# A change to a kernel

A Trainium2 kernel in raw Bass. Each change is traced through the code before it is run; then its result is given, and at the end why.

## The inputs

From the reference program:

~~~python
D_MODEL = 1024
BATCH = 1
SEQ = 256
DEPTH = 1
D_MIX = D_MODEL
ATT_HEADS = 8
HEAD_DIM = 64
D_ATT = ATT_HEADS * HEAD_DIM
CONV_GROUPS = 8
D_CONV = D_MIX - D_ATT
CONV_WIDTH = 31
Q_BLOCK = 128
N_EXPERTS = 32
TOP_K = 4
D_FF = 1024
SWIGLU_LIMIT = 7.0
SWIGLU_ALPHA = 1.702
RMS_EPS = 1e-6
LN_EPS = 1e-5
MASK_VALUE = -1e30
D_IN = 3 * D_ATT + ATT_HEADS + 2 * D_CONV
kernel_name = "hybrid_fox_conformer_moe_layer"
_drawn_inputs = setup_inputs
def setup_inputs(seed: int = 0) -> dict:
    key = jax.random.key(seed)
    ks = jax.random.split(key, 20)
    f32 = jnp.float32
    nrm = lambda k, shape, s: jax.random.normal(k, shape, f32) * s
    return {
        "x": nrm(ks[0], (BATCH, SEQ, D_MODEL), 1.0),
        "norm_mix_g": 1.0 + nrm(ks[1], (D_MODEL,), 0.02),
        "w_in": nrm(ks[2], (D_MODEL, D_IN), D_MODEL ** -0.5),
        "b_f": jax.random.uniform(ks[3], (ATT_HEADS,), f32, 1.0, 5.0),
        "b_glu": nrm(ks[4], (2 * D_CONV,), 0.02),
        "w_dw": nrm(ks[5], (CONV_WIDTH, D_CONV), CONV_WIDTH ** -0.5),
        "b_dw": nrm(ks[6], (D_CONV,), 0.02),
        "ln_g": 1.0 + nrm(ks[7], (D_CONV,), 0.02),
        "ln_b": nrm(ks[8], (D_CONV,), 0.02),
        "w_out": nrm(ks[9], (D_MIX, D_MODEL), D_MIX ** -0.5),
        "norm_ffn_g": 1.0 + nrm(ks[10], (D_MODEL,), 0.02),
        "w_router": nrm(ks[11], (D_MODEL, N_EXPERTS), D_MODEL ** -0.5),
        "b_router": nrm(ks[12], (N_EXPERTS,), 0.01),
        "w_gu": nrm(ks[13], (N_EXPERTS, D_MODEL, 2 * D_FF), D_MODEL ** -0.5),
        "b_gu": nrm(ks[14], (N_EXPERTS, 2 * D_FF), 0.02),
        "w_down": nrm(ks[15], (N_EXPERTS, D_FF, D_MODEL), D_FF ** -0.5),
        "b_down": nrm(ks[16], (N_EXPERTS, D_MODEL), 0.02),
        "norm_final_g": 1.0 + nrm(ks[17], (D_MODEL,), 0.02),
    }
def setup_inputs(seed=0):
    import zlib
    import numpy as np
    out = dict(_drawn_inputs(seed))
    spreads = {}
    factors = {'b_gu': 5.555, 'b_down': 6.379, 'norm_final_g': 2.869}
    for name, (base, spread) in spreads.items():
        noise = np.random.default_rng([zlib.crc32(name.encode()), seed]).standard_normal(out[name].shape)
        drawn = base * np.exp(spread * noise) if base else spread * noise
        out[name] = __import__('jax').numpy.asarray(drawn.astype(out[name].dtype))
    for name, factor in factors.items():
        out[name] = (out[name] * factor).astype(out[name].dtype)
    return out
~~~

## The kernel

This version passes the check below. Parts that the changes do not touch are left out, as marked.

~~~python
from contextlib import ExitStack
import concourse.bass as bass
import numpy as np
from concourse import mybir
F32 = mybir.dt.float32
BF16 = mybir.dt.bfloat16
I32 = mybir.dt.int32
U32 = mybir.dt.uint32
ALU = mybir.AluOpType
ACT = mybir.ActivationFunctionType
AX = mybir.AxisListType
P = 128
TOP_K = 4
Q_BLOCK = 128
SWIGLU_LIMIT = 7.0
SWIGLU_ALPHA = 1.702
# ... lines 17 to 24 left out
CAP = 64
def hybrid_layer(nc, x, norm_mix_g, w_in, b_f, b_glu, w_dw, b_dw, ln_g, ln_b, w_out, norm_ffn_g,
# ... lines 27 to 31 left out
    DH = D_ATT // HEADS
    TAPS = w_dw.shape[0]
    E = w_router.shape[1]
# ... lines 35 to 39 left out
    HALF = D // 2
# ... lines 41 to 49 left out
    UP_UNITS, DOWN_UNITS = KB, FB // 2
    UNITS = UP_UNITS + DOWN_UNITS
# ... lines 52 to 55 left out
    SEQUENCE = [(e, u) for e in range(E - 2) for u in range(UNITS)]
    SEQUENCE += [(e, u) for e in (E - 2, E - 1) for u in range(UP_UNITS)]
    SEQUENCE += [(e, u) for e in (E - 2, E - 1) for u in range(UP_UNITS, UNITS)]
    SEQUENCE += [(E, u) for u in range(UNITS)]
    PLACE = {unit_: n for n, unit_ in enumerate(SEQUENCE)}
    SPARE_PLACE, GAIN_PLACE = RING, UNITS * E + UNITS
    FINE_UP_TO, FINE_FROM = UNITS * 6, UNITS * (E - 2)
    def ups_used(e):
        return PLACE[e, UP_UNITS - 1] + 1
    def downs_used(e):
        return PLACE[e, UNITS - 1] + 1
# ... lines 67 to 70 left out
    def load_sizes():
        sizes = [2] * SLOTS + [1, 1]
        while sum(sizes) < len(SEQUENCE):
            n = sum(sizes)
            if FINE_FROM <= n < UNITS * E:
                sizes.append(1 if n >= UNITS * E - 2 else 2)
            elif n < FINE_UP_TO:
                sizes.append(2)
            else:
                sizes.append(UP_GROUP if n % UNITS < UP_UNITS else DOWN_GROUP)
# ... lines 81 to 93 left out
    with ExitStack() as ctx:
        def sb(name, shape, dt):
            return ctx.enter_context(nc.sbuf_tensor(name, shape, dt))
        def sem(name):
            return ctx.enter_context(nc.semaphore(name))
        ring = sb("ring", [P, SLOTS * SLOT], F32)
        main = sb("main", [P, 16 * BLOCK], F32)
        spare = sb("spare", [P, 2 * BLOCK], F32)
# ... lines 102 to 109 left out
        gate_h, sig_h, up_h = (blocks(n) for n in (6, 7, 8))
# ... lines 111 to 145 left out
        bgu_rows = sb("bgu_rows", [P, HALF], F32)
        bgu_wide = spare[:, :]
        assert 4 * E == P
        extra_sel = sb("extra_sel", [P, 2, 2, CAP], F32)
        gates_t = extra_sel[0:E, :, :, :].rearrange("p u h c -> p (u h c)")
        ident = sb("ident", [P, P], F32)
        ident_b = sb("ident_b", [P, P], BF16)
        causal = sb("causal", [P, P], BF16)
        upto = sb("upto", [P, P], BF16)
        ones_b = sb("ones_b", [P, P], BF16)
        mean_w = unit(15)[:, 5 * SEQ - P:5 * SEQ]
        count = sb("count", [P, SEQ], F32)
        cols = sb("cols", [P, 36], F32)
        dw_cols = unit(16)[:, 6 * SEQ:6 * SEQ + CB * TAPS].rearrange("p (c j) -> p c j", c=CB)
# ... lines 160 to 165 stand in the diff
        amax = sb("amax", [P, len(GROUPS), 4], F32)
        asum = sb("asum", [P, len(GROUPS), 4], F32)
        logits = sb("logits", [P, TB, E + 8 - TOP_K], F32)
        others = blocks(9)[:, 0:TB * (E + 8 - TOP_K)].rearrange("p (t e) -> p t e", t=TB)
        top8 = sb("top8", [P, TB, 8], F32)
        weights = sb("weights", [P, TB, E], F32)
        top_s = sb("top_s", [P, 2, TB], F32)
        chosen = sb("chosen", [P, TB, E], F32)
        chosen_b = sb("chosen_b", [P, TB, E], BF16)
        gates = sb("gates", [P, TB, E], F32)
        place = sb("place", [P, TB, E + 1], F32)
        over_f = sb("over_f", [1, 4, E], F32)
        over = sb("over", [1, 2, E], I32)
        over_all = sb("over_all", [1, 1], I32)
        select = sb("select", [P, TB, CAP], BF16)
        weighted = sb("weighted", [P, TB, 2 * CAP], F32)
        resid = ctx.enter_context(nc.psum_tensor("resid", [P, TB, D], F32))
        work = ctx.enter_context(nc.psum_tensor("work", [P, 4, 512], F32))
        GATE_BANK, UP_BANK, TURN_BANK, OUT_BANK = range(4)
        S_BANKS, T_BANK, O_BANK = (2, 3, 1, 2, 1, 2), 3, 0
        def act_bank(n):
            return TURN_BANK if isinstance(n, int) and n < E - 1 else GATE_BANK
        x_in = [sem(f"x_in{t}") for t in range(TB)]
        vecs_in, dw_in, wf_in, bf_in = sem("vecs_in"), sem("dw_in"), sem("wf_in"), sem("bf_in")
        bgu_in, router_in, final_gain_in = sem("bgu_in"), sem("router_in"), sem("final_gain_in")
        bdown_in, decay_in, result_out = sem("bdown_in"), sem("decay_in"), sem("result_out")
        glu_in = [{name: sem(f"{name}_in{half}") for name in PIECES[:2]} for half in range(2)]
        piece_in = {name: sem(f"{name}_in") for name in PIECES[2:]}
        load_full = [sem(f"load_full{s}") for s in range(LOAD_SEMS)]
        units_used, spare_in = sem("units_used"), sem("spare_in")
        BDOWN_EXPERT = 4
        ident_step, ident_ready, consts_step, consts_ready = sem("ident_step"), sem("ident_ready"), sem("consts_step"), sem("consts_ready")
        count_step, count_ready, aug_zeroed = sem("count_step"), sem("count_ready"), sem("aug_zeroed")
        pads_ready = sem("pads_ready")
        x_squared, x_mean, x_root, x_scale, xn_ready = sem("x_squared"), sem("x_mean"), sem("x_root"), sem("x_scale"), sem("xn_ready")
        vecs_turned, cols_ready, xn_turned, xnt_ready, x_added = sem("vecs_turned"), sem("cols_ready"), sem("xn_turned"), sem("xnt_ready"), sem("x_added")
        xnt_acted, resid_opened = sem("xnt_acted"), sem("resid_opened")
        wf_zeroed, f_sum_ready, f_done, f_copied, taps_turned = sem("wf_zeroed"), sem("f_sum_ready"), sem("f_done"), sem("f_copied"), sem("taps_turned")
        proj_done, proj_copied, u_ready = sem("proj_done"), sem("proj_copied"), sem("u_ready")
        taps_started, sum_cleared, tap_done, fg_step, decay_exp, decay_ready = sem("taps_started"), sem("sum_cleared"), sem("tap_done"), sem("fg_step"), sem("decay_exp"), sem("decay_ready")
        mean_done, centred, squared, squares_summed, var_done, var_ready, root_ready = sem("mean_done"), sem("centred"), sem("squared"), sem("squares_summed"), sem("var_done"), sem("var_ready"), sem("root_ready")
        ln_step, normed, swish_sig, conv_ready = sem("ln_step"), sem("normed"), sem("swish_sig"), sem("conv_ready")
        squares_paired = sem("squares_paired")
        scores_done, max_step, max_ready, exp_done, sum_step, probs_ready = sem("scores_done"), sem("max_step"), sem("max_ready"), sem("exp_done"), sem("sum_step"), sem("probs_ready")
        probs_turned, probs_t_ready, att_done, att_copied = sem("probs_turned"), sem("probs_t_ready"), sem("att_done"), sem("att_copied")
        conv_added, h_done, h_copied, h_squared, h_mean, h_root, h_scale = sem("conv_added"), sem("h_done"), sem("h_copied"), sem("h_squared"), sem("h_mean"), sem("h_root"), sem("h_scale")
        h1_copied, h_turned, ht_ready = sem("h1_copied"), sem("h_turned"), sem("ht_ready")
        part_act, part_dve, part_pool, part_last = sem("part_act"), sem("part_dve"), sem("part_pool"), sem("part_last")
        logits_done = sem("logits_done")
        top_step, top_diff, top_exp, gates_ready = sem("top_step"), sem("top_diff"), sem("top_exp"), sem("gates_ready")
        sentinels_ready, logits_scaled, largest_ready, lowest_masked = sem("sentinels_ready"), sem("logits_scaled"), sem("largest_ready"), sem("lowest_masked")
        others_ready, choice_ready, chosen_ready = sem("others_ready"), sem("choice_ready"), sem("chosen_ready")
        places_done, gates_turned, gates_t_ready, place_ready, over_ready = sem("places_done"), sem("gates_turned"), sem("gates_t_ready"), sem("place_ready"), sem("over_ready")
        select_ready, gathered, tok_t_ready = sem("select_ready"), sem("gathered"), sem("tok_t_ready")
        weighted_ready, weighted_turned, scatter_ready = sem("weighted_ready"), sem("weighted_turned"), sem("scatter_ready")
# ... lines 221 to 226 stand in the diff
        FIRST = 2
        OPS = TAPS - FIRST + 2
        BANK_OF = {n: (n - 1) % 4 for n in range(1, 10)} | {10: 1, 11: 0}
        LN_BANK = 2
        HALVES = 2 * TB
        HT_BANKS = ((1, 2), (0, 1))
        LOGITS_BANKS = (3, 2)
        def piece(name):
            return slot_of_piece(name).rearrange("p (k n) -> p k n", k=4 if name.startswith("out") else KB)
        def chunk(s):
            return ring[:, s * SLOT:(s + 1) * SLOT]
# ... lines 238 to 254 left out
        def _(sp):
# ... lines 256 to 263 left out
            for half in range(2):
                for name in PIECES[:2]:
                    c = PIECE_COLS[name] + 256 * half
                    src = w_in[:, c:c + 256].rearrange("(k p) n -> p k n", p=P)
                    sp.dma_start(piece(name)[:, :, 256 * half:256 * half + 256], src).then_inc(glu_in[half][name], 16)
# ... lines 269 to 302 left out
            for k, (first, size) in enumerate(LOADS):
                if first >= UNITS * E:
# ... lines 305 to 307 left out
                if first > SPARE_PLACE:
                    sp.wait_ge(units_used, used_for(first + size - 1))
                elif k in released:
                    for used in released[k]:
                        sp.wait_ge(*used)
# ... lines 313 to 317 left out
            sp.wait_ge(units_used, used_for(GAIN_PLACE))
            sp.dma_start(final_gain, norm_final_g.partition_broadcast(P)).then_inc(final_gain_in, 16)
            def extra(e, r, o):
                sp.wait_ge(units_used, o * UNITS + UNITS * E)
                for k, (first, size) in enumerate(LOADS):
                    if first >= UNITS * E:
                        from_ = weight_rows(e, first - UNITS * E, size)
                        sp.dma_start(ring_rows(first, size, from_.shape[1]), from_).then_inc(load_full[k % LOAD_SEMS], 16)
            extras(sp, extra, experts_over(sp))
            for n in range(HALVES):
                t, half = n // 2, slice(n % 2 * HALF, (n % 2 + 1) * HALF)
                if n < 2:
                    sp.wait_ge(result_ready, n + 1)
                else:
                    sp.wait_ge((last_ready, last_half_ready)[n - 2], 1)
                sp.dma_start(out[0, t * P:(t + 1) * P, half], result[:, t, half]).then_inc(result_out, 16)
            sp.wait_ge(result_out, 16 * HALVES)
        @block.gpsimd
        def _(pool):
            nc.gpsimd.memset(ident[:, :], 0.0).then_inc(ident_step, 1)
# ... lines 338 to 343 stand in the diff
            nc.gpsimd.memset(ones_b[:, :], 1.0).then_inc(consts_ready, 1)
            nc.gpsimd.memset(ident_b[:, :], 0.0).then_inc(consts_step, 1)
            nc.gpsimd.memset(causal[:, :], 0.0).then_inc(consts_step, 1)
            nc.gpsimd.memset(upto[:, :], 1.0).then_inc(consts_step, 1)
            pool.wait_ge(consts_step, 3)
            nc.gpsimd.affine_select(out=ident_b[:, :], in_=ident_b[:, :], compare_op=ALU.not_equal, fill=1.0,
                                    base=0, pattern=[[-1, P]], channel_multiplier=1).then_inc(consts_ready, 1)
            nc.gpsimd.affine_select(out=causal[:, :], in_=causal[:, :], compare_op=ALU.is_ge, fill=MASK_VALUE,
                                    base=0, pattern=[[-1, P]], channel_multiplier=1).then_inc(consts_ready, 1)
            nc.gpsimd.affine_select(out=upto[:, :], in_=upto[:, :], compare_op=ALU.is_ge, fill=0.0,
                                    base=0, pattern=[[1, P]], channel_multiplier=-1).then_inc(consts_ready, 1)
            pool.wait_ge(consts_ready, 5)
# ... lines 356 to 376 left out
            for h in range(2):
                half = slice(h * HALF, (h + 1) * HALF)
                pool.wait_ge(o_gained, h + 1)
                nc.gpsimd.tensor_scalar(result[:, 0, half], result[:, 0, half], stat[:, 10:11], None, ALU.mult).then_inc(result_ready, 1)
        @block.scalar
        def _(act):
# ... lines 383 to 385 left out
            def mean_square(src, junk, into, done):
                nc.scalar.activation(junk, src, ACT.Square, accum_out=into).then_inc(done, 1)
            act.wait_ge(ident_ready, 1)
            nc.scalar.activation(stat[:, 15:16], ident[:, 0:1], ACT.Sqrt)
# ... lines 390 to 395 left out
            nc.scalar.activation(cols[:, :], work[:, 3, 0:36], ACT.Copy).then_inc(cols_ready, 1)
            act.wait_ge(cols_ready, 1)
            act.wait_ge(xn_turned, 2)
            for k in range(4):
                done = nc.scalar.activation(xn_t[:, 4 + k, 0:P], work[:, 1, k * P:(k + 1) * P], ACT.Copy,
                                            scale=cols[:, G_MIX + 4 + k:G_MIX + 5 + k])
            done.then_inc(xnt_acted, 1)
            act.wait_ge(resid_opened, 1)
            for t in range(TB):
                nc.scalar.activation(resid[:, t, :], x_sb[:, t, :], ACT.Copy).then_inc(x_added, 1)
# ... lines 406 to 408 left out
            nc.scalar.activation(f_parts, work[:, 0, 0:SEQ], ACT.Copy).then_inc(f_copied, 1)
            act.wait_ge(taps_turned, 1)
            act.wait_ge(count_ready, 1)
            nc.scalar.activation(dw_cols[:, :, :], work[:, 3, 0:32 * CB].rearrange("p (c j) -> p c j", c=CB)[:, :, 0:TAPS],
                                 ACT.Copy).then_inc(cols_ready, 1)
            act.wait_ge(proj_done, 1)
            act.wait_ge(bf_in, 16)
            nc.scalar.activation(fg[:, 0, :], work[0:HEADS, 0, 0:SEQ], ACT.Identity, bias=bf_col[:, :]).then_inc(proj_copied, 1)
# ... lines 417 to 422 left out
            for c in range(CB):
                act.wait_ge(proj_done, 2 + c)
                nc.scalar.activation(conv_y[:, c, :], work[:, (1 + c) % 4, SEQ:2 * SEQ], ACT.Sigmoid,
                                     bias=cols[:, B_G + c:B_G + c + 1])
                nc.scalar.activation(u_pad[:, c, PAD:PAD + SEQ], work[:, (1 + c) % 4, 0:SEQ], ACT.Identity,
                                     bias=cols[:, B_A + c:B_A + c + 1]).then_inc(proj_copied, 1)
                act.wait_ge(u_ready, c + 1)
                nc.scalar.activation(conv_y[:, c, :], u_pad[:, c, 0:SEQ], ACT.Identity, scale=dw_cols[:, c, 0:1],
                                     bias=cols[:, B_DW + c:B_DW + c + 1]).then_inc(taps_started, 1)
                nc.scalar.activation(conv_odd[:, c, :], u_pad[:, c, 1:1 + SEQ], ACT.Copy, scale=dw_cols[:, c, 1:2]).then_inc(taps_started, 1)
# ... lines 433 to 436 left out
            def split_heads(n):
                dst, first = (q_aug if n < 8 else k_aug), 4 * (n % 2)
                act.wait_ge(proj_done, n)
                for odd in range(2):
                    h = first + odd
                    done = nc.scalar.activation(
                        dst[0:DH, h:h + 3:2, :],
                        work[DH * odd:DH * odd + DH, BANK_OF[n], :].rearrange("p (c t) -> p c t", c=2), ACT.Copy)
                done.then_inc(proj_copied, 1)
# ... lines 446 to 448 left out
            for h in range(2):
                rows = slice(2 * E * h, 2 * E * (h + 1))
                nc.scalar.activation(bgu_rows[rows, :].rearrange("p (j b) -> p j b", b=4),
                                     bgu_wide[rows, :].rearrange("p (j h b) -> p h j b", h=2, b=4)[:, h, :, :], ACT.Copy).then_inc(bgu_ready, 1)
            split_heads(8)
            split_heads(9)
            def copy_values(n):
                act.wait_ge(proj_done, n)
                nc.scalar.activation(v_sb[:, n - 10, :], work[:, BANK_OF[n], :], ACT.Copy).then_inc(proj_copied, 1)
            def exps(g):
# ... lines 459 to 463 left out
                for n in range(len(heads)):
                    done = nc.scalar.activation(probs(g)[:, n * w:(n + 1) * w], work[:, S_BANKS[g], n * w:(n + 1) * w],
                                                ACT.Exp, scale=SCALE, bias=amax[:, g, n:n + 1], accum_out=asum[:, g, n:n + 1])
                done.then_inc(exp_done, 1)
            def copy_output(qb):
                act.wait_ge(att_done, 2 if qb == 0 else len(GROUPS))
                nc.scalar.activation(att_y[:, :, qb * P:(qb + 1) * P], work[:, O_BANK, :].rearrange("p (k t) -> p k t", k=4),
                                     ACT.Copy).then_inc(att_copied, 1)
            exps(0)
            exps(1)
            act.wait_ge(centred, 1)
            nc.scalar.activation(ln_tmp, conv_y, ACT.Square).then_inc(squared, 1)
# ... lines 476 to 481 stand in the diff
                                     bias=cols[:, LN_B + c:LN_B + c + 1]).then_inc(swish_sig, 1)
            copy_values(11)
            exps(2)
            exps(3)
            copy_output(0)
            for g in range(4, len(GROUPS)):
                exps(g)
            def root_h(t):
                act.wait_ge(h_mean, 1 if t == 0 else 3)
                nc.scalar.activation(stat[:, 12 + t:13 + t], stat[:, 10 + t:11 + t], ACT.Sqrt).then_inc(h_root, 1)
            def square_h1(half):
                act.wait_ge(h1_copied, half + 1)
                cut = slice(half * HALF, (half + 1) * HALF)
                mean_square(hn[1][:, cut], squares_junk[1][:, cut], (stat[:, 9:10], stat[:, 0:1])[half],
                            h_squared)
            def cast_first_part(t, cut):
                act.wait_ge(h_scale, t + 1)
                nc.scalar.activation(hn_parts[t][0][:, cut], hn[t][:, cut], ACT.Copy, scale=stat[:, 14 + t:15 + t]).then_inc(part_act, 1)
            def cast_second_part(t, cut, rests):
                act.wait_ge(part_dve, rests)
                nc.scalar.activation(hn_parts[t][1][:, cut], hn[t][:, cut], ACT.Copy).then_inc(part_act, 1)
            whole, halves = slice(0, D), (slice(0, HALF), slice(HALF, D))
# ... lines 504 to 510 left out
            square_h1(0)
            square_h1(1)
            root_h(1)
            cast_first_part(1, halves[0])
            cast_first_part(1, halves[1])
            cast_second_part(1, halves[0], 2)
            cast_second_part(1, halves[1], 3)
            act.wait_ge(top_diff, 1)
            nc.scalar.activation(weights[:, :, :], weights[:, :, :], ACT.Exp).then_inc(top_exp, 1)
            def copy_gates():
                act.wait_ge(gates_turned, 1)
                nc.scalar.activation(gates_t, work[0:E, TURN_BANK, 0:SEQ], ACT.Copy).then_inc(gates_t_ready, 1)
# ... lines 523 to 535 stand in the diff
                    act.wait_ge(scattered, scattered_before)
                nc.scalar.activation(scatter_sb[buffer][0:rows, :], work[0:rows, TURN_BANK, 0:TB * P], ACT.Copy).then_inc(scatter_ready, 1)
            def copy_half(buffer, parity, h, bank=OUT_BANK):
                return nc.scalar.activation(y_sb[buffer][h][parity * CAP:(parity + 1) * CAP, :],
                                            work[h * CAP:(h + 1) * CAP, bank, :], ACT.Copy)
            def copy_results(used, buffer, parity):
                act.wait_ge(units_used, used)
                copy_half(buffer, parity, 0)
                copy_half(buffer, parity, 1).then_inc(y_ready, 1)
            def expert(e):
# ... lines 546 to 552 stand in the diff
                    copy_scatter(pair, pair % 2, P, (pair - 1) * HALVES if pair > 1 else None)
                if e == E - 1:
# ... lines 555 to 561 stand in the diff
            for e in range(E):
                expert(e)
                if e == 2:
                    load_bdown()
                if e == BDOWN_EXPERT - 1:
                    copy_gates()
            nc.scalar.activation(stat[:, 13:14], stat[:, 14:15], ACT.Sqrt)
            act.wait_ge(units_used, E * UNITS)
            copy_half((E - 1) // 2 % 2, (E - 1) % 2, 1, UP_BANK).then_inc(y_last, 1)
            total = experts_over(act)
            extras(act, extra, total)
            nc.scalar.activation(stat[:, 15:16], stat[:, 14:15], ACT.Sqrt).then_inc(o_root, 1)
            for t in range(TB):
                for h in range(2):
                    act.wait_ge(scattered, total * (HALVES * (SEQ // CAP - 1)) + (HALVES * (PAIRS - 1) + 2 * t + h + 1))
                    mean_square(resid[:, t, h * HALF:(h + 1) * HALF], work[:, GATE_BANK + h, :],
# ... lines 578 to 580 left out
                if t == TB - 1:
                    act.wait_ge(o_scale, TB)
                    act.wait_ge(o_gained, HALVES)
                    nc.scalar.activation(result[:, t, HALF:D], result[:, t, HALF:D], ACT.Copy, scale=stat[:, 10 + t:11 + t])\
                        .then_inc(last_half_ready, 1)
        @block.vector
        def _(dve):
            V = nc.vector
            def inv_rms(n, src, mid, into, squared_sem, mean_sem, root_sem, scale_sem, roots_before=0):
                dve.wait_ge(squared_sem, n + 1)
                V.tensor_scalar(mid[0], src, 1.0 / D, RMS_EPS, ALU.mult, ALU.add).then_inc(mean_sem, 1)
# ... lines 592 to 594 left out
            def inv_rms_of_halves(n, squared_before, first, second, partial, mid, into, squared_sem, mean_sem, root_sem, scale_sem,
                                  roots_before=0):
                dve.wait_ge(squared_sem, squared_before + 1)
                V.tensor_scalar(partial, first, 1.0 / D, RMS_EPS, ALU.mult, ALU.add).then_inc(mean_sem, 1)
                dve.wait_ge(mean_sem, squared_before + 1)
                dve.wait_ge(squared_sem, squared_before + 2)
                V.tensor_scalar(mid[0], second, 1.0 / D, partial, ALU.mult, ALU.add).then_inc(mean_sem, 1)
# ... lines 602 to 605 left out
            V.tensor_reduce(f_sum[:, :], ident[:, :].rearrange("p (i h) -> p h i", i=4)[:, 0:HEADS, :], AX.X, ALU.add).then_inc(f_sum_ready, 1)
            for t in range(TB):
                inv_rms(t, stat[:, t:t + 1], (stat[:, 2 + t:3 + t], stat[:, 4 + t:5 + t]), stat[:, 6 + t:7 + t],
                        x_squared, x_mean, x_root, x_scale)
                V.tensor_scalar(xn[:, t, :], x_sb[:, t, :], stat[:, 6 + t:7 + t], None, ALU.mult).then_inc(xn_ready, 1)
            dve.wait_ge(cols_ready, 1)
            for n in (0, 2, 3):
                t, g = n // 2, n % 2
                dve.wait_ge(xn_turned, n + 1)
                V.tensor_tensor(xn_t[:, 4 * g:4 * g + 4, t * P:(t + 1) * P], work[:, n, :].rearrange("p (k t) -> p k t", k=4),
                                cols[:, G_MIX + 4 * g:G_MIX + 4 * g + 4].unsqueeze(2).to_broadcast([P, 4, P]),
                                ALU.mult).then_inc(xnt_ready, 1)
            dve.wait_ge(proj_copied, 1)
            V.scalar_tensor_tensor(fg[:, 1, :], fg[:, 0, :], -1.0, fg[:, 0, :], ALU.mult, ALU.min).then_inc(fg_step, 1)
            dve.wait_ge(decay_exp, 1)
            V.tensor_scalar(fg[:, 3, :], fg[:, 2, :], 1.0, None, ALU.add).then_inc(fg_step, 1)
# ... lines 622 to 625 left out
            V.tensor_tensor_scan(fg[:, 4, :], fg[:, 1, :], fg[:, 5, :], 0.0, ALU.mult, ALU.add).then_inc(fg_step, 1)
            dve.wait_ge(fg_step, 5)
            V.tensor_scalar(fg[:, 2, :], fg[:, 4, :], 1.0 / SCALE, None, ALU.mult).then_inc(decay_ready, 1)
            V.tensor_scalar(fg[:, 3, :], fg[:, 4, :], -1.0 / SCALE, None, ALU.mult).then_inc(decay_ready, 1)
            V.memset(channel_sum, 0.0).then_inc(sum_cleared, 1)
            dve.wait_ge(sum_cleared, 1)
            def glu(c):
                dve.wait_ge(proj_copied, c + 2)
                V.tensor_tensor(u_pad[:, c, PAD:PAD + SEQ], u_pad[:, c, PAD:PAD + SEQ], conv_y[:, c, :], ALU.mult)\
                    .then_inc(u_ready, 1)
                dve.wait_ge(u_ready, c + 1)
            def row_max(g):
# ... lines 638 to 643 left out
                V.tensor_scalar(amax[:, g, 0:len(heads)], amax[:, g, 0:len(heads)], -SCALE, None, ALU.mult)\
                    .then_inc(max_ready, 1)
            glu(0)
            for c in range(CB):
                dve.wait_ge(taps_started, 2 * c + 2)
                for j in range(FIRST, TAPS):
# ... lines 650 to 652 left out
                    V.scalar_tensor_tensor(acc, u_pad[:, c, j:j + SEQ], dw_cols[:, c, j:j + 1], acc, ALU.mult, ALU.add)\
# ... lines 654 to 659 left out
                V.tensor_tensor(conv_y[:, c, :], conv_y[:, c, :], conv_odd[:, c, :], ALU.add).then_inc(tap_done, 1)
                dve.wait_ge(tap_done, c * OPS + OPS - 1)
                V.tensor_tensor(channel_sum, channel_sum, conv_y[:, c, :], ALU.add).then_inc(tap_done, 1)
# ... lines 663 to 666 left out
            def normalise(g):
# ... lines 668 to 674 left out
                V.tensor_tensor(view, view, asum[:, g, 0:n].unsqueeze(2).to_broadcast([P, n, w]), ALU.mult)\
# ... lines 676 to 683 left out
            V.tensor_tensor(ln_tmp[:, 0:2, :], ln_tmp[:, 0:2, :], ln_tmp[:, 2:4, :], ALU.add).then_inc(squares_paired, 1)
            dve.wait_ge(squares_paired, 1)
            V.tensor_tensor(channel_sum, ln_tmp[:, 0, :], ln_tmp[:, 1, :], ALU.add).then_inc(squares_summed, 1)
            normalise(1)
            dve.wait_ge(var_done, 1)
            V.tensor_scalar(ln_s[:, 0, :], work[:, LN_BANK, SEQ:2 * SEQ], LN_EPS, None, ALU.add).then_inc(var_ready, 1)
# ... lines 690 to 692 left out
            for c in range(CB):
                V.scalar_tensor_tensor(conv_y[:, c, :], conv_y[:, c, :], cols[:, LN_G + c:LN_G + c + 1], ln_s[:, 0, :],
                                       ALU.mult, ALU.mult).then_inc(normed, 1)
            copy_turned(0)
            for c in range(CB):
                dve.wait_ge(swish_sig, c + 1)
                V.scalar_tensor_tensor(conv_y[:, c, :], conv_y[:, c, :], cols[:, LN_B + c:LN_B + c + 1], ln_tmp[:, c, :],
                                       ALU.add, ALU.mult).then_inc(conv_ready, 1)
# ... lines 701 to 715 left out
            def copy_h_turned(t, g):
                dve.wait_ge(h_turned, 2 * t + g + 1)
                V.tensor_tensor(h_t[t][:, 4 * g:4 * g + 4, :], work[:, HT_BANKS[t][g], :].rearrange("p (k t) -> p k t", k=4),
                                cols[:, G_FFN + 4 * g:G_FFN + 4 * g + 4].unsqueeze(2).to_broadcast([P, 4, P]),
                                ALU.mult).then_inc(ht_ready, 1)
            def less_first_part(t, cut, casts):
                dve.wait_ge(part_act, casts)
                V.scalar_tensor_tensor(hn[t][:, cut], hn[t][:, cut], stat[:, 14 + t:15 + t], hn_parts[t][0][:, cut],
                                       ALU.mult, ALU.subtract).then_inc(part_dve, 1)
            def third_part(t, cut, casts):
                dve.wait_ge(part_act, casts)
                V.tensor_tensor(hn_parts[t][2][:, cut], hn[t][:, cut], hn_parts[t][1][:, cut], ALU.subtract).then_inc(part_last, 1)
            whole, halves = slice(0, D), (slice(0, HALF), slice(HALF, D))
            def choose():
                for t in range(TB):
                    dve.wait_ge(logits_done, t + 1)
                    V.scalar_tensor_tensor(logits[:, t, 0:E], work[:, LOGITS_BANKS[t], 0:E], stat[:, 14 + t:15 + t], br_row[:, :],
                                           ALU.mult, ALU.add).then_inc(logits_scaled, 1)
# ... lines 734 to 760 left out
            for half in (slice(0, HALF), slice(HALF, D)):
                dve.wait_ge(h_done, 2 + half.start // HALF)
                V.tensor_copy(interleaved(hn[1][:, half]), neighbours(resid[:, 1, half])).then_inc(h1_copied, 1)
            copy_h_turned(1, 0)
            dve.wait_ge(h_squared, 2)
            V.tensor_scalar(stat[:, 1:2], stat[:, 9:10], 1.0 / D, RMS_EPS, ALU.mult, ALU.add).then_inc(h_mean, 1)
            dve.wait_ge(h_mean, 2)
            dve.wait_ge(h_squared, 3)
            V.tensor_scalar(stat[:, 11:12], stat[:, 0:1], 1.0 / D, stat[:, 1:2], ALU.mult, ALU.add).then_inc(h_mean, 1)
# ... lines 770 to 776 left out
            V.tensor_tensor(place[:, :, 0:E], work[:, TURN_BANK, 0:TB * E].rearrange("p (t e) -> p t e", t=TB), chosen[:, :, :],
                            ALU.mult).then_inc(place_ready, 1)
            dve.wait_ge(place_ready, 1)
            def select_tokens(e, r, g):
                dve.wait_ge(gathered, g)
                for t in range(TB):
                    done = V.tensor_scalar(select[:, t, :], count[:, bass.ds(r * CAP, CAP)], place[:, t, bass.ds(e, 1)], None,
                                           ALU.is_equal)
                done.then_inc(select_ready, 1)
            def weigh_tokens(e, r, parity, turned_before):
                if turned_before is not None:
                    dve.wait_ge(weighted_turned, turned_before)
                for t in range(TB):
                    done = V.tensor_scalar(weighted[:, t, parity * CAP:(parity + 1) * CAP], count[:, bass.ds(r * CAP, CAP)],
                                           place[:, t, bass.ds(e, 1)], gates[:, t, bass.ds(e, 1)], ALU.is_equal, ALU.mult)
# ... lines 792 to 810 stand in the diff
            copy_tokens(0)
            dve.wait_ge(top_exp, 1)
            then(V.tensor_tensor(weights[:, :, :], weights[:, :, :], chosen[:, :, :], ALU.mult))
            then(V.reduce_sum(top_s[:, 0, :], weights[:, :, :], AX.X))
            then(V.reciprocal(top_s[:, 1, :], top_s[:, 0, :]))
            V.tensor_tensor(gates[:, :, :], weights[:, :, :], top_s[:, 1, :].unsqueeze(2).to_broadcast([P, TB, E]), ALU.mult)\
                .then_inc(gates_ready, 1)
            dve.wait_ge(gates_ready, 1)
            then(V.tensor_scalar(over_f[:, 0, :], work[0:1, TURN_BANK, TB * E:TB * E + E], float(CAP), None, ALU.is_gt))
            then(V.memset(over_f[:, 3, :], 1.0))
            then(V.tensor_tensor_scan(over_f[:, 1, :], over_f[:, 3, :], over_f[:, 0, :], 0.0, ALU.mult, ALU.add))
            then(V.tensor_tensor(over_f[:, 2, :], over_f[:, 1, :], over_f[:, 0, :], ALU.subtract))
# ... lines 823 to 825 left out
            def expert(e):
# ... lines 827 to 829 left out
                expert_pass(e, ups_used(e))
# ... lines 831 to 834 left out
            def extra(e, r, o):
# ... lines 836 to 838 left out
                for h in range(2):
                    done = V.tensor_copy(extra_sel[:, :, h, :], ident[:, bass.ds(2 * e + 2 * E * h, 2)].unsqueeze(2).to_broadcast([P, 2, CAP]))
                done.then_inc(extra_sel_ready, 1)
                expert_pass(o + E, o * UNITS + ups_used(E))
            dve.wait_ge(units_used, E * UNITS)
            V.tensor_copy(y_sb[(E - 1) // 2 % 2][0][CAP:P, :], work[0:CAP, UP_BANK, :]).then_inc(y_ready, 1)
            extras(dve, extra, experts_over(dve))
            dve.wait_ge(final_gain_in, 16)
            def gained(t, h):
                half = slice(h * HALF, (h + 1) * HALF)
                dve.wait_ge(o_squared, 2 * t + h + 1)
                V.tensor_tensor(result[:, t, half], resid[:, t, half], final_gain[:, half], ALU.mult).then_inc(o_gained, 1)
            for t in range(TB):
                gained(t, 0)
                V.tensor_scalar(stat[:, 4 + t:5 + t], stat[:, 2 * t:2 * t + 1], 1.0 / D, RMS_EPS, ALU.mult, ALU.add).then_inc(o_mean, 1)
                dve.wait_ge(o_mean, 2 * t + 1)
                dve.wait_ge(o_squared, 2 * t + 2)
                V.tensor_scalar(stat[:, 6 + t:7 + t], stat[:, 2 * t + 1:2 * t + 2], 1.0 / D, stat[:, 4 + t:5 + t], ALU.mult, ALU.add)\
# ... lines 857 to 861 left out
                if t == TB - 1:
                    dve.wait_ge(o_gained, 2 * t + 1)
                    V.tensor_scalar(result[:, t, 0:HALF], result[:, t, 0:HALF], stat[:, 10 + t:11 + t], None, ALU.mult).then_inc(last_ready, 1)
        @block.tensor
        def _(pe):
            def mm(out_, lhsT, rhs, start, stop):
                return nc.tensor.matmul(out_, lhsT, rhs, start=start, stop=stop, skip_group_check=True)
            def keep_warm(n, out_):
                for _ in range(n):
                    mm(out_, ident[:, :], ident[:, :], True, True)
            pe.wait_ge(ident_ready, 1)
            def open_resid():
                bits = ident[:, :].bitcast(BF16)
                for t in range(TB):
                    for h in range(2):
                        for half in range(2):
                            at = h * HALF + half * 2 * P
                            last = mm(resid[:, t, at:at + 2 * P], bits[:, 0:P], bits, half == 0, False)
# ... lines 880 to 882 left out
            def turn_normed(n):
                t, g = n // 2, n % 2
                pe.wait_ge(xn_ready, t + 1)
                for j in range(4):
                    last = nc.tensor.transpose(work[:, n, j * P:(j + 1) * P], xn[:, t, (4 * g + j) * P:(4 * g + j + 1) * P], ident[:, :])
                last.then_inc(xn_turned, 1)
            pe.wait_ge(vecs_in, 16 * 6)
            nc.tensor.transpose(work[:, 3, 0:28], vec_rows, ident[0:28, 0:28])
            for b in range(4):
                last = nc.tensor.transpose(work[:, 3, G_FFN + b:G_FFN + KB:4], gain_rows[:, b:4 * P:4], ident[0:2, 0:2])
# ... lines 893 to 911 left out
            for c in range(CB):
                last = nc.tensor.transpose(work[:, 3, 32 * c:32 * c + TAPS], dw_rows[:, c * P:(c + 1) * P], ident[0:TAPS, 0:TAPS])
# ... lines 914 to 954 left out
            def turn(g):
# ... lines 956 to 960 left out
                for b in range(4):
                    last = nc.tensor.transpose(work[:, T_BANK, b * P:(b + 1) * P], probs(g)[:, b * P:(b + 1) * P], ident[:, :])
                last.then_inc(probs_turned, 1)
            def weigh_values(g):
# ... lines 965 to 971 left out
                for h in heads:
                    to = work[DH * (h % 2):DH * (h % 2) + DH, O_BANK, (h // 2) * P:(h // 2 + 1) * P]
                    for s in range(qb + 1):
                        last = mm(to, v_sb[:, s, h * DH:(h + 1) * DH], probs_t[:, g % 2, b * P:(b + 1) * P], s == 0, s == qb)
# ... lines 976 to 1041 left out
            def turn_h(t, g):
# ... lines 1043 to 1049 left out
                for j in range(4):
                    last = nc.tensor.transpose(work[:, HT_BANKS[t][g], j * P:(j + 1) * P], hn[t][:, (4 * g + j) * P:(4 * g + j + 1) * P],
                                               ident[:, :])
# ... lines 1053 to 1074 left out
            def bias(e, banks=(GATE_BANK, UP_BANK)):
                for bank in banks:
                    for h in range(2):
                        row = 2 * E * h + 2 * e + bank
                        mm(work[CAP * h:CAP * (h + 1), bank, :], ident[:, row:row + 1].to_broadcast([P, CAP]), bgu_rows[:, :], True, False)
            pe.wait_ge(bgu_ready, 2)
            bias(0, (GATE_BANK,))
# ... lines 1082 to 1088 left out
            bias(0, (UP_BANK,))
# ... lines 1090 to 1096 left out
            def turn_gates():
                pe.wait_ge(gates_ready, 1)
                pe.wait_ge(over_ready, 1)
                for t in range(TB):
                    last = nc.tensor.transpose(work[0:E, TURN_BANK, t * P:(t + 1) * P], gates[:, t, :], ident[:, :])
# ... lines 1102 to 1111 left out
            def turn_weights():
                for t in range(TB):
                    last = nc.tensor.transpose(work[:, TURN_BANK, t * P:(t + 1) * P], weighted[:, t, :], ident[:, :])
# ... lines 1115 to 1121 left out
            def extra_bias(e, o):
                pe.wait_ge(extra_sel_ready, o + 1)
                for bank in (GATE_BANK, UP_BANK):
                    mm(work[:, bank, :], extra_sel[:, bank, :, :].rearrange("p h c -> p (h c)"), bgu_rows[:, :], True, False)
            def up(g, e, o=None):
                pe.wait_ge(tok_t_ready, g + 1)
                for kb in range(KB):
                    n = PLACE[e, kb]
                    arrived_unit(n, o)
                    for bank in (GATE_BANK, UP_BANK):
                        for h in range(2):
                            w = unit(unit_at(n))[:, bank * D_FF:(bank + 1) * D_FF].rearrange("p (j h b) -> p h j b", h=2, b=4)[:, h, :, :]
                            to = work[CAP * h:CAP * (h + 1), bank, :].rearrange("p (j b) -> p j b", b=4)
                            last = mm(to, tok_t[:, kb, :], w, False, kb == KB - 1)
                    last.then_inc(units_used, 1)
# ... lines 1137 to 1148 stand in the diff
                    arrived_unit(n, o)
                    for b in range(2):
                        f = 2 * u + b
                        lhsT = (last_act_t if is_last else act_t)[:, f % 4, (f // 4) * CAP:(f // 4 + 1) * CAP]
                        row = spare_rows[b] if n == SPARE_PLACE else unit(unit_at(n))[:, b * D:(b + 1) * D]
                        for h in range(2):
                            last = mm(work[CAP * h:CAP * (h + 1), UP_BANK if is_last else OUT_BANK, :], lhsT, row[:, h * HALF:(h + 1) * HALF],
                                      f == 0, f == FB - 1)
                    last.then_inc(units_used, 1)
            def expert(e):
                pair, parity, before = e // 2, e % 2, (e // 2 + 1) % 2
                up(e, e)
# ... lines 1161 to 1170 stand in the diff
                    add_bdown()
                if e > 1:
                    pe.wait_ge(scatter_ready, pair)
                    scatter(before, parity, 0)
                turn_act(e)
                if e > 1:
                    scatter(before, parity, 1)
                if e < E - 2:
                    pe.wait_ge(tok_t_ready, e + 2)
                    down(e, e)
                if parity == 1:
                    pe.wait_ge(weighted_ready, e + 1)
                    turn_weights()
                if e == BDOWN_EXPERT - 1:
                    pe.wait_ge(scatter_ready, pair + 1)
                    turn_gates()
# ... lines 1187 to 1193 stand in the diff
                turn_weights()
                scatter(before, 1, 1)
                down(e - 1, e - 1, between=lambda: turn_act(e))
                down(e, e)
            def gather_first():
                pe.wait_ge(select_ready, 1)
                pe.wait_ge(part_pool, 1)
                pe.wait_ge(part_act, 6)
                for n in range(3 * TB):
                    if n == 3 * TB - 1:
                        pe.wait_ge(part_last, 2)
# ... lines 1205 to 1248 left out
~~~

## The check

Each version is built for the chip and then run in the instruction-level simulator with its race detector on. The run must end, and the outputs must be finite and agree with the reference within bounds. A version can fail by a data race, a semaphore race, a deadlock, NaN or inf, wrong values, a read of memory that it has not written, or a refusal by the build. The simulator fills memory that was never written with NaN and refuses most reads of bytes that still belong to an earlier tile.

## Change 1, to the kernel above

~~~diff
--- before.py
+++ after.py
@@ -160,6 +160,8 @@
         G_MIX, B_A, B_G, B_DW, LN_G, LN_B, G_FFN = 0, 8, 12, 16, 20, 24, 28
         f_sum = sb("f_sum", [P, HEADS], F32)
         bf_col = sb("bf_col", [HEADS, 1], F32)
+        limits = sb("limits", [P, 2], F32)
+        sig_limit = limits[:, 1:2]
         wr_sb = sb("wr_sb", [P, KB, E], F32)
         br_row = sb("br_row", [P, E], F32)
         stat = sb("stat", [P, 16], F32)
@@ -221,6 +223,7 @@
         gate_clamped, up_clamped, sig_ready, glu_ready, act_ready = sem("gate_clamped"), sem("up_clamped"), sem("sig_ready"), sem("glu_ready"), sem("act_ready")
         act_turned, act_t_ready, y_ready, scattered = sem("act_turned"), sem("act_t_ready"), sem("y_ready"), sem("scattered")
         y_last, extra_sel_ready, bgu_ready = sem("y_last"), sem("extra_sel_ready"), sem("bgu_ready")
+        limit_ready = sem("limit_ready")
         o_squared, o_mean, o_root, o_scale, result_ready = sem("o_squared"), sem("o_mean"), sem("o_root"), sem("o_scale"), sem("result_ready")
         o_gained, last_ready = sem("o_gained"), sem("last_ready")
         last_half_ready = sem("last_half_ready")
@@ -338,6 +341,7 @@
             pool.wait_ge(ident_step, 1)
             nc.gpsimd.affine_select(out=ident[:, :], in_=ident[:, :], compare_op=ALU.not_equal, fill=1.0,
                                     base=0, pattern=[[-1, P]], channel_multiplier=1).then_inc(ident_ready, 1)
+            nc.gpsimd.memset(limits[:, 0:1], SWIGLU_LIMIT)
             nc.gpsimd.memset(wf_sb[:, :, :], 0.0).then_inc(wf_zeroed, 1)
             nc.gpsimd.memset(u_pad[:, :, 0:PAD], 0.0).then_inc(pads_ready, 1)
             nc.gpsimd.memset(mean_w[:, :], 1.0 / D_CONV).then_inc(consts_ready, 1)
@@ -476,6 +480,7 @@
             copy_values(10)
             act.wait_ge(var_ready, 1)
             nc.scalar.activation(ln_s[:, 1, :], ln_s[:, 0, :], ACT.Sqrt).then_inc(root_ready, 1)
+            nc.scalar.activation(sig_limit, limits[:, 0:1], ACT.Sigmoid, scale=SWIGLU_ALPHA).then_inc(limit_ready, 1)
             for c in range(CB):
                 act.wait_ge(normed, c + 1)
                 nc.scalar.activation(ln_tmp[:, c, :], conv_y[:, c, :], ACT.Sigmoid,
@@ -523,13 +528,15 @@
             def load_bdown():
                 act.wait_ge(units_used, SPARE_PLACE + 2)
                 act.dma_start(bdown_sb, b_down).then_inc(bdown_in, 16)
-            def gate_sigmoid(n):
-                act.wait_ge(gate_clamped, n + 1)
-                nc.scalar.activation(sig_h, gate_h, ACT.Sigmoid, scale=SWIGLU_ALPHA).then_inc(sig_ready, 1)
+            def gate_sigmoid(used):
+                act.wait_ge(units_used, used)
+                nc.scalar.activation(sig_h, work[:, GATE_BANK, :], ACT.Sigmoid, scale=SWIGLU_ALPHA).then_inc(sig_ready, 1)
             def copy_act(n):
-                act.wait_ge(act_turned, n + 1)
                 to = last_act_flat if isinstance(n, int) and n == E - 1 else act_t_flat
-                nc.scalar.activation(to, work[:, act_bank(n), :], ACT.Copy).then_inc(act_t_ready, 1)
+                for half in range(2):
+                    cut = slice(half * 2 * P, (half + 1) * 2 * P)
+                    act.wait_ge(act_turned, n * 2 + half + 1)
+                    nc.scalar.activation(to[:, cut], work[:, act_bank(n), cut], ACT.Copy).then_inc(act_t_ready, 1)
             def copy_scatter(pair, buffer, rows, scattered_before):
                 act.wait_ge(weighted_turned, pair + 1)
                 if scattered_before is not None:
@@ -546,7 +553,7 @@
                 pair = e // 2
                 if 0 < e < E - 1:
                     copy_results(downs_used(e - 1), (e - 1) // 2 % 2, (e - 1) % 2)
-                gate_sigmoid(e)
+                gate_sigmoid(ups_used(e))
                 if e < E - 1:
                     copy_act(e)
                 if e % 2 == 1:
@@ -555,7 +562,7 @@
                     copy_act(e)
                     copy_results(downs_used(e - 1), (e - 1) // 2 % 2, (e - 1) % 2)
             def extra(e, r, o):
-                gate_sigmoid(o + E)
+                gate_sigmoid(o * UNITS + ups_used(E))
                 copy_act(o + E)
                 copy_scatter(o + PAIRS, 0, CAP, (o + PAIRS) * HALVES)
                 copy_results(o * UNITS + downs_used(E), 0, 0)
@@ -792,19 +799,19 @@
                 done.then_inc(weighted_ready, 1)
             def expert_pass(n, used):
                 dve.wait_ge(units_used, used)
+                V.tensor_scalar(up_h, work[:, UP_BANK, :], SWIGLU_LIMIT, -SWIGLU_LIMIT, ALU.min, ALU.max).then_inc(up_clamped, 1)
+                dve.wait_ge(sig_ready, n + 1)
                 V.tensor_scalar(gate_h, work[:, GATE_BANK, :], SWIGLU_LIMIT, None, ALU.min).then_inc(gate_clamped, 1)
-                V.tensor_scalar(up_h, work[:, UP_BANK, :], SWIGLU_LIMIT, -SWIGLU_LIMIT, ALU.min, ALU.max).then_inc(up_clamped, 1)
                 dve.wait_ge(gate_clamped, n + 1)
-                dve.wait_ge(sig_ready, n + 1)
-                V.tensor_tensor(sig_h, sig_h, gate_h, ALU.mult).then_inc(glu_ready, 1)
+                V.scalar_tensor_tensor(sig_h, sig_h, sig_limit, gate_h, ALU.min, ALU.mult).then_inc(glu_ready, 1)
                 dve.wait_ge(glu_ready, n + 1)
                 dve.wait_ge(up_clamped, n + 1)
-                V.scalar_tensor_tensor(gate_h.rearrange("p (b j) -> p j b", b=4), up_h.rearrange("p (j b) -> p j b", b=4), 1.0,
-                                       sig_h.rearrange("p (j b) -> p j b", b=4), ALU.add, ALU.mult).then_inc(act_ready, 1)
+                V.scalar_tensor_tensor(gate_h, up_h, 1.0, sig_h, ALU.add, ALU.mult).then_inc(act_ready, 1)
             def copy_tokens(g):
                 dve.wait_ge(gathered, g + 1)
                 V.tensor_tensor(tok_t, work[:, OUT_BANK, :].rearrange("p (k c) -> p k c", k=KB),
                                 cols[:, G_FFN:G_FFN + KB].unsqueeze(2).to_broadcast([P, KB, CAP]), ALU.mult).then_inc(tok_t_ready, 1)
+            dve.wait_ge(limit_ready, 1)
             select_tokens(0, 0, 0)
             third_part(1, halves[0], 5)
             third_part(1, halves[1], 6)
@@ -1137,12 +1144,14 @@
             def turn_act(n):
                 pe.wait_ge(act_ready, n + 1)
                 for j in range(4):
-                    last = nc.tensor.transpose(work[:, act_bank(n), j * P:(j + 1) * P], gate_h[:, j * P:(j + 1) * P], ident[:, :])
-                last.then_inc(act_turned, 1)
+                    done = nc.tensor.transpose(work[:, act_bank(n), j * P:(j + 1) * P], gate_h.rearrange("p (j b) -> p b j", b=4)[:, j, :], ident[:, :])
+                    if j % 2 == 1:
+                        done.then_inc(act_turned, 1)
             def down(g, e, o=None, between=None):
-                pe.wait_ge(act_t_ready, g + 1)
                 is_last = e == E - 1
                 for u in range(DOWN_UNITS):
+                    if u % 2 == 0:
+                        pe.wait_ge(act_t_ready, g * 2 + min(u // 2, 1) + 1)
                     if u == DOWN_UNITS // 2 and between is not None:
                         between()
                     n = PLACE[e, UP_UNITS + u]
@@ -1161,10 +1170,10 @@
                 if e > 0:
                     pe.wait_ge(y_ready, e)
                 gather(e + 1)
+                pe.wait_ge(up_clamped, e + 1)
+                bias(e + 1, (UP_BANK,))
                 pe.wait_ge(gate_clamped, e + 1)
                 bias(e + 1, (GATE_BANK,))
-                pe.wait_ge(up_clamped, e + 1)
-                bias(e + 1, (UP_BANK,))
                 if e == 0:
                     pe.wait_ge(over_ready, 1)
                 if e == BDOWN_EXPERT:
@@ -1187,7 +1196,7 @@
             def last_expert(e):
                 pair, before = e // 2, (e // 2 + 1) % 2
                 up(e, e)
-                pe.wait_ge(act_t_ready, e)
+                pe.wait_ge(act_t_ready, 2 * e)
                 pe.wait_ge(scatter_ready, pair)
                 scatter(before, 1, 0)
                 pe.wait_ge(weighted_ready, e + 1)
~~~

### Trace

1. The diff, hunk by hunk:
 - Hunk 1: new SBUF tensor `limits` [P, 2] F32; `sig_limit` names column 1.
 - Hunk 2: new semaphore `limit_ready`.
 - Hunk 3: a Pool memset of `limits[:, 0:1]` to 7.0, with no increment.
 - Hunk 4: an ACT Sigmoid from column 0 into `sig_limit`, incrementing `limit_ready`.
 - Hunk 5: `gate_sigmoid` waits on `units_used` and reads PSUM GATE_BANK; `copy_act` becomes two 256-column halves, each with its own `act_turned` wait and `act_t_ready` increment.
 - Hunks 6 and 7: the callers pass `ups_used(e)` and `o * UNITS + ups_used(E)`.
 - Hunk 8: `expert_pass` clamps up first, waits for `sig_ready`, clamps gate, applies the limit by `min`, and writes `gate_h` unpermuted; DVE waits for `limit_ready`.
 - Hunk 9: `turn_act` reads `gate_h` with stride 4 and increments `act_turned` after j=1 and j=3; `down` waits at even u.
 - Hunk 10: the UP bias now precedes the GATE bias.
 - Hunk 11: `last_expert` waits for `act_t_ready` at `2 * e`.

2. Are the `limits` bytes written before they are read? Pool memsets column 0 before `wf_sb`, `pads_ready` and `mean_w`. ACT reads it only after `act.wait_ge(var_ready, 1)`. That chain passes through work on `mean_w` and on `dw_cols`, but some of the waits are left out. The GPSIMD page of the Trainium skill has each Q7 core taking instructions in order over its own partitions, so the later memset's completion on every core implies this one's. Column 1 is written by ACT, and DVE waits `dve.wait_ge(limit_ready, 1)` before any pass. The two columns do not overlap. The operands are a [P, 1] fp32 scalar and SBUF tensors, all from partition 0. This suspicion closes, apart from the lines not printed.

3. Is the new arithmetic equal? Sigmoid is monotone, so sigmoid(1.702·min(g, 7)) = min(sigmoid(1.702·g), sigmoid(11.914)). `V.scalar_tensor_tensor(sig_h, sig_h, sig_limit, gate_h, ALU.min, ALU.mult)` gives that times the clamped gate. Equal.

4. Does ACT's GATE_BANK read collide or go unordered? At expert 0 the wait is `ups_used(0)` = 8, and `units_used` counts only completed units on PE. ACT reads GATE_BANK while DVE reads UP_BANK: different banks. DVE reads GATE_BANK only after `dve.wait_ge(sig_ready, n + 1)`. PE refills GATE_BANK after `gate_clamped`, and therefore after both reads. UP_BANK is refilled after `up_clamped`. Closed.

5. Can ACT overwrite `sig_h` while DVE still reads the previous pass's copy? `gate_clamped` used to order this. Now, before `gate_sigmoid(e)`, ACT has run `copy_act(e - 1)`, which waits for `act_turned`; PE's turn waits for `act_ready`, DVE's last read of `sig_h`. For e = E-1 the predecessor is `copy_act(E - 2)`, and for the first extra pass `copy_act(E - 1)`. Closed by the `act_ready` wait.

6. Does the new DVE wait on `sig_ready` form a cycle? ACT at e > 0 first runs `copy_results(downs_used(e - 1), ...)`, and PE has issued those downs before `up(e)`. ACT then needs only `ups_used(e)`. PE's `gather(e + 1)` waits for `y_ready`, which comes from that same `copy_results`. After e = 3, `copy_gates` waits on `turn_gates`, which PE runs before `up(4)`. No cycle.

7. Does the `gate_h` layout still match? `w` is read as "p (j h b)", and `to` writes column (j b) on rows CAP·h. The old multiply wrote (b j), so block b held contiguous columns. Now `gate_h.rearrange("p (j b) -> p b j", b=4)[:, j, :]` picks the same b with stride 4. Transposed block b has columns 0..63 for h=0 and 64..127 for h=1. The `down` operand `[:, f % 4, (f // 4) * CAP:...]` therefore means b = f % 4, h = f // 4. The values match.

8. `act_turned` counts: expert 0 gives 1 and 2, expert 15 gives 31 and 32, expert 31 gives 63 and 64. `copy_act` waits for `n * 2 + half + 1`: the same numbers. `act_t_ready` goes to 2 per expert. At `last_expert`, e = 31, the wait is 62, both halves of expert 30. The counts agree.

9. What may PE do while ACT copies half 0? `turn_act` increments after j=1 and goes on to transposes j=2 and 3 in `work[:, act_bank(n), ...]`, the same bank. ACT's `copy_act` is then free to read columns 0:256 of that bank on all partitions. Nothing makes PE wait between j=1 and j=2. The columns are disjoint, but the PSUM page of the Trainium skill says a TensorE write and a ScalarE read in one bank × quadrant at once raise PSUM_COLLISION even at disjoint columns. This is an unordered bank conflict in every expert.

10. Does `down` wait for the half it reads? ACT's half 0 covers columns 0:256, blocks b = 0 and 1; half 1 covers blocks 2 and 3 (P = 128 columns each, as `turn_act` places them). The definitions of `act_t` and `act_t_flat` are left out, but indexing by `f % 4` and by CAP within a block fits only the block order of step 7.
 For expert 0, g = 0, D_FF = 1024, FB = 8, DOWN_UNITS = 4:
 - u=0: waits for `act_t_ready` ≥ 1; f = 0, 1; blocks 0, 1. Covered by half 0.
 - u=1: no wait, since `u % 2 == 0` is false; f = 2, 3; blocks 2, 3. These are half 1, whose increment brings the count to 2.
 - u=2: waits for ≥ 2; f = 4, 5; blocks 0, 1 again.
 - u=3: f = 6, 7; blocks 2, 3, now covered.
 So at u=1 PE's LDWEIGHTS reads `act_t[:, 2, 0:64]` and `act_t[:, 3, 0:64]` with only the first half's copy confirmed. The split treats units 0–1 as using half 0, while f % 4 runs through all four blocks in those two units.

11. Does any other wait order u=1 after half 1? Before `down(e, e)` PE waits for `tok_t_ready`, a DVE increment from `copy_tokens` that depends on the gather, not on ACT's second copy. `arrived_unit` by its name concerns the weight loads; its body is left out. The `units_used` increments are PE's own. In `expert(0)` no `scatter` intervenes, as `if e > 1` is false. ACT's write of half 1 and PE's read at u=1 are thus unordered by the printed waits, beginning with expert 0 and recurring for e < E-2. Only `down(E - 2)` is covered, by the wait for 62.

12. Remaining places: the bias reorder matches the DVE order `up_clamped` then `gate_clamped`. WAR on `act_t` is safe: ACT's later copy waits on a PE turn issued after the previous `down`, and matmuls complete in order.

13. Ranking: the missing wait at u=1 is a read-after-write race between ACT and PE that holds on any schedule as an absence of order. The bank conflict of step 9 is of the same class and is met slightly earlier, at the first `turn_act`. Both point to the race detector at expert 0. If the second copy is late, the result would also be stale or unwritten data, but the unordered access comes first. The forecast is a data race.

Verdict before the run: it fails with a data race (chance of passing: 5 in 100).

### Result

The version failed with a data race.

~~~text
PsumBankConflict: PSUM bank conflict (core 0): Activation READ(work) and the earlier PE WRITE(work) both use PSUM bank 6, partitions 0-31, and nothing orders them: the earlier instruction is PE instruction #487 and engine Activation is only synchronized with PE instructions through #485.
Prior Instruction I-2818 :  PE Matmult out=[dt.float32@work_set+1408:[[2048, 128], [1, 128]]] in=[dt.float32@ident_set:[[128, 128], [1, 128]], dt.float32@main_set+3075:[[8192, 128], [4, 128]]] start_tensor_calc=True stop_tensor_calc=True is_transpose=True tile_size=(128, 128) tile_position=(0, 0)  update:S[act_turned]++1
Current Instruction I-638 : ACT Activation wait:S[act_turned]>=1 out=[dt.float32@main_set+512:[[8192, 128], [1, 256]]] in=[dt.float32@work_set+1024:[[2048, 128], [1, 256]], 0, 1, 0] func=ActivationFunctionType.Copy  update:S[act_t_ready]++1
~~~

## Trying a fix

Step 9 found it: #487 is transpose j=3 (`work` offset 1408, TURN_BANK); I-638, waiting for `act_turned` ≥ 1, knows only j=1, #485. Signal once, after j=3, keeping both copies; step 10's same slip needs `down` to wait for half 1 at u=1.

~~~diff
--- before.py
+++ after.py
@@ -534,7 +534,7 @@
             def copy_act(n):
                 to = last_act_flat if isinstance(n, int) and n == E - 1 else act_t_flat
+                act.wait_ge(act_turned, n + 1)
                 for half in range(2):
                     cut = slice(half * 2 * P, (half + 1) * 2 * P)
-                    act.wait_ge(act_turned, n * 2 + half + 1)
                     nc.scalar.activation(to[:, cut], work[:, act_bank(n), cut], ACT.Copy).then_inc(act_t_ready, 1)
             def copy_scatter(pair, buffer, rows, scattered_before):
@@ -1146,11 +1146,10 @@
                 for j in range(4):
                     done = nc.tensor.transpose(work[:, act_bank(n), j * P:(j + 1) * P], gate_h.rearrange("p (j b) -> p b j", b=4)[:, j, :], ident[:, :])
-                    if j % 2 == 1:
-                        done.then_inc(act_turned, 1)
+                done.then_inc(act_turned, 1)
             def down(g, e, o=None, between=None):
                 is_last = e == E - 1
                 for u in range(DOWN_UNITS):
-                    if u % 2 == 0:
-                        pe.wait_ge(act_t_ready, g * 2 + min(u // 2, 1) + 1)
+                    if u < 2:
+                        pe.wait_ge(act_t_ready, g * 2 + u + 1)
                     if u == DOWN_UNITS // 2 and between is not None:
                         between()
~~~

ACT reads the bank only after all four transposes, and `down` reads blocks 2 and 3 only after the second copy. `act_turned` reaches n + 1 per pass; `act_t_ready` still gains two, so 62 in `last_expert` holds. While half 1 is copied, `down` writes OUT_BANK or UP_BANK, not the bank read. In `expert`, `turn_weights` follows both waits; in `last_expert` it follows the wait for 62. The remaining risk is a left-out use of either count, or an extra pass, which looks small. Chance of passing: 90 in 100.

The patched version passed the check.

The run confirms the patch; it was not run on a chip. It cures the reported conflict: ACT reads only after the last transpose, and `down` still may start after the first copy. It gives up the first copy's overlap with transposes j=2 and 3. The wait at u=1 rests on step 10's inference about the left-out `act_t` layout, and no run tested that hunk alone.

## Why change 1 failed

The rule comes from the PSUM page of the Trainium skill: engines are kept apart by bank and 32-partition quadrant, whatever the columns. Before the change, `last.then_inc(act_turned, 1)` stood after the whole loop of transposes, so PE had none left to write when ACT began. A chip is exposed too: overlapping accesses raise PSUM_COLLISION and mostly give the reader wrong data. The overlap itself was not run.

The trace in hindsight. Step 9 decided it. Step 13 ranked the wait at u=1 above it, but the message is about the bank.

Step 12's reason does not reach the last expert's copy: "ACT's later copy waits on a PE turn issued after the previous `down`". `turn_act(E - 1)` runs inside `down(e - 1, e - 1, between=...)`, at u=2; what separates that copy is `last_act_flat`, whose definition is left out. Step 6's "ACT at e > 0 first runs" `copy_results` also fails at e = E-1: the guard `0 < e < E - 1` skips it there, ACT runs it only after `copy_act(E - 1)`, and PE issues `down(E - 2)` after `up(E - 1)`.

The fault of steps 10 and 11 is not in the message and no run showed it by itself. Step 11's "recurring for e < E-2" is too narrow: by the same reading, `down(E - 1)` met it too. Step 2 leaned on left-out lines; the patched version's run reported no fault there.

To carry over. When a semaphore is split so that a reader starts on half of a PSUM bank, check whether the writer still has instructions to issue into the same bank and 32-partition quadrant; disjoint columns do not separate two engines there.
